# A change to a kernel

A Trainium2 kernel in raw Bass. Each change is traced through the code before it is run; then its result is given, and at the end why.

## The inputs

From the reference program:

~~~python
D_MODEL = 1024
BATCH = 1
SEQ = 512
DEPTH = 1
DEC_BATCH = 8
DEC_SEQ = 4
PAST_LEN = 4096
PAGE_SIZE = 128
D_CONV = D_MODEL
CONV_WIDTH = 31
CONV_BUF = CONV_WIDTH - 1
M_HEADS = 4
D_M = 2 * D_MODEL
DV = D_M // M_HEADS
DK = DV // 2
D_QK = M_HEADS * DK
D_FF = 4 * D_MODEL
CHUNK = 128
EPS = 1e-6
FGATE_BIAS_INIT = 3.0
IN_SIZES = (D_CONV, D_CONV, D_QK, D_QK, D_M, D_M, M_HEADS, M_HEADS, D_MODEL, D_MODEL)
D_IN = sum(IN_SIZES)
kernel_name = "conformer_mlstm_gated_hybrid_step"
_drawn_inputs = setup_inputs
def setup_inputs(seed: int = 0) -> dict:
    key = jax.random.key(seed)
    ks = jax.random.split(key, 32)
    nrm = jax.random.normal
    f32 = jnp.float32
    x_prompt = nrm(ks[0], (BATCH, SEQ, D_MODEL), f32)
    x_sample = nrm(ks[1], (DEC_BATCH, DEC_SEQ, D_MODEL), f32)
    state_conv = nrm(ks[2], (DEPTH, DEC_BATCH, CONV_BUF, D_CONV), f32)
    state_C = 0.1 * nrm(ks[3], (DEPTH, DEC_BATCH, M_HEADS, DV, DK), f32)
    state_n = 0.5 * nrm(ks[4], (DEPTH, DEC_BATCH, M_HEADS, DK), f32)
    state_m = nrm(ks[5], (DEPTH, DEC_BATCH, M_HEADS), f32)
    def gain(k, n):
        return 1.0 + 0.05 * nrm(k, (DEPTH, n), f32)
    f_start = sum(IN_SIZES[:7])
    b_in = 0.02 * nrm(ks[8], (DEPTH, D_IN), f32)
    b_in = b_in.at[:, f_start:f_start + M_HEADS].add(FGATE_BIAS_INIT)
    return {
        "x_prompt": x_prompt,
        "x_sample": x_sample,
        "state_conv": state_conv,
        "state_C": state_C,
        "state_n": state_n,
        "state_m": state_m,
        "g_pre_mix": gain(ks[6], D_MODEL),
        "w_in": nrm(ks[7], (DEPTH, D_MODEL, D_IN), f32) * D_MODEL ** -0.5,
        "b_in": b_in,
        "w_dw": nrm(ks[9], (DEPTH, CONV_WIDTH, D_CONV), f32) * CONV_WIDTH ** -0.5,
        "b_dw": 0.02 * nrm(ks[10], (DEPTH, D_CONV), f32),
        "g_cln": gain(ks[11], D_CONV),
        "b_cln": 0.02 * nrm(ks[12], (DEPTH, D_CONV), f32),
        "w_conv_out": nrm(ks[13], (DEPTH, D_CONV, D_MODEL), f32) * D_CONV ** -0.5,
        "g_mh": gain(ks[14], D_M),
        "w_m_out": nrm(ks[15], (DEPTH, D_M, D_MODEL), f32) * D_M ** -0.5,
        "w_o": nrm(ks[16], (DEPTH, D_MODEL, D_MODEL), f32) * D_MODEL ** -0.5,
        "g_post_mix": gain(ks[17], D_MODEL),
        "g_pre_ff": gain(ks[18], D_MODEL),
        "w_ff1": nrm(ks[19], (DEPTH, D_MODEL, D_FF), f32) * D_MODEL ** -0.5,
        "b_ff1": 0.02 * nrm(ks[20], (DEPTH, D_FF), f32),
        "w_ff2": nrm(ks[21], (DEPTH, D_FF, D_MODEL), f32) * D_FF ** -0.5,
        "b_ff2": 0.02 * nrm(ks[22], (DEPTH, D_MODEL), f32),
        "g_post_ff": gain(ks[23], D_MODEL),
    }
def setup_inputs(seed=0):
    import zlib
    import numpy as np
    out = dict(_drawn_inputs(seed))
    spreads = {}
    factors = {'b_cln': 5.042, 'b_ff1': 4.228, 'b_ff2': 6.01}
    for name, (base, spread) in spreads.items():
        noise = np.random.default_rng([zlib.crc32(name.encode()), seed]).standard_normal(out[name].shape)
        drawn = base * np.exp(spread * noise) if base else spread * noise
        out[name] = __import__('jax').numpy.asarray(drawn.astype(out[name].dtype))
    for name, factor in factors.items():
        out[name] = (out[name] * factor).astype(out[name].dtype)
    return out
~~~

## The kernel

This version passes the check below. Parts that the changes do not touch are left out, as marked.

~~~python
import concourse.bass as bass
from concourse import mybir
from contextlib import ExitStack
P = 128
D_MODEL = 1024
KT = D_MODEL // P
SEQ = 512
DEC_B, DEC_T = 8, 4
NS = DEC_B * DEC_T
TT = SEQ + NS
HALF = TT // 2
WIDTH = 31
HIST = WIDTH - 1
SROW = HIST + DEC_T
UCOLS = HIST + SEQ + DEC_B * SROW
HEADS = 4
DV, DK = 512, 256
VT, QT = DV // P, DK // P
ST = SEQ // P
EPS = 1e-6
CHUNK = KT * P
RING = 4
C_RING = 4
HID = 16
PERHEAD = 2 * QT + 2 * VT
C_GLU = 0
C_HEAD = C_GLU + 2 * KT
C_GATE = C_HEAD + HEADS * PERHEAD
C_CONV = C_GATE + 2 * KT
C_MEM = C_CONV + KT
C_OUT = C_MEM + 2 * KT
C_FF = C_OUT + KT
PERHALF = HID + 2 * KT
N_CHUNKS = C_FF + 2 * PERHALF
USES = ["q0", "q1", "k0", "k1", "v0", "kts", "v1", "v2", "v3", "v4",
        "o0", "cu0", "cu1", "o1", "cu2", "cu3", "o2", "cu4", "cu5", "o3", "cu6", "cu7",
        "pv0", "pv1", "pv2", "pv3", "cc01", "cc23"]
USES_HEAD = len(USES) // 2
BY_CHUNK = {"q0": 0, "q1": 1, "k0": 2, "k1": 3, "v4": 7, "o0": 8, "o1": 9, "o2": 10, "o3": 11}
BY_SLOT = [[n for n in USES[s::2] if n not in BY_CHUNK] for s in range(2)]
S_HEAD = KT
S_GATE = S_HEAD + HEADS * USES_HEAD
S_CONV = S_GATE + KT
S_MEM = S_CONV + KT // 2
S_OUT = S_MEM + KT // 2
S_FF = S_OUT + KT // 2
S_HALF = HID // 2 + KT // 2
COLS = {}
# ... lines 49 to 51 left out
                  ("g_pre_ff", 8), ("b_ff1", 32), ("b_ff2", 8), ("g_post_ff", 8)):
    COLS[_name] = _at
    _at += _n
N_COLS = _at
R_NEGM, R_M, R_WINTER, R_WK, R_DEC = 0, TT, 2 * TT, 2 * TT + NS, 2 * TT + 2 * NS
N_ROW = R_DEC + DEC_B
PT_AT = [0, 512, 896, 1152, 1280]
N_PT = 1280 + NS
ST_AT = [(0, 0), (1, 0), (2, 0), (1, 384), (2, 256)]
V_TAPS = [(4, 6), (6, 9), (9, 12), (12, 14)]
C_TAPS = [(16, 18), (18, 18), (18, 20), (20, 21), (21, 23), (23, 24), (24, 26), (26, 27)]
DVE_PER_HEAD = 145
class Steps:
    def __init__(self):
        self.n, self.off = 0, 0
    def loop(self, i, per):
        self.start, self.per, self.off = self.n, per, i * per
    def leave(self, turns):
        assert self.n - self.start == self.per, (self.n - self.start, self.per)
        self.n, self.off = self.start + self.per * turns, 0
    def add(self):
        self.n += 1
        return self.off + self.n
def hybrid_layer(nc, xT, wstream, w_gates, cols, b_gates, b_v, w_dw, hist, c_in, n_in, m_in,
                 yT, conv_p, conv_s, c_p, n_p, m_p, c_s, n_s, m_s):
    f32, f32r = mybir.dt.float32, mybir.dt.float32r
    ALU = mybir.AluOpType
    ACT = mybir.ActivationFunctionType
    X = mybir.AxisListType.X
    rows_dram = nc.dram_tensor("head_rows", (HEADS, N_ROW), f32, kind="Internal").ap()
    ctx = ExitStack()
    with ctx:
        cursor = [4224]
        def at(name, shape, dt, where=None):
            size = 4
            for n in shape[1:]:
                size *= n
            size = (size + 31) // 32 * 32
            where_ = cursor[0] if where is None else where
            t = nc.alloc_sbuf_tensor_at(name, shape, dt, offset=where_)
            if where is None:
                cursor[0] += size
            assert max(cursor[0], where_ + size) <= 229344, (name, cursor[0])
            return t
        wraw = at("wraw", [P, 2, KT, P], f32)
        whi = at("whi", [P, RING, KT, P], f32r)
        wlo = at("wlo", [P, RING, KT, P], f32r)
# ... lines 99 to 103 left out
        causal_s = at("causal_s", [NS, DEC_B, DEC_T], f32)
        own = at("own", [NS, DEC_B], f32)
        nold = at("nold", [P, HEADS, QT, DEC_B], f32)
        nnew = at("nnew", [P, HEADS, QT, DEC_B], f32)
        npn = at("npn", [P, HEADS, QT], f32)
        eps = at("eps", [P, 1], f32)
        acol = at("acol", [P, ST + 1, HEADS], f32)
        wkcol = at("wkcol", [NS, HEADS], f32)
        mcol = at("mcol", [NS, HEADS], f32)
        xa0 = cursor[0]
        ahi = at("ahi", [P, KT, TT], f32r)
        alo = at("alo", [P, KT, TT], f32r)
        mhi = at("mhi", [P, 2 * KT, TT], f32r, xa0)
        hm0 = cursor[0]
        hm = at("hm", [P, 2 * KT, TT], f32)
        mlo = at("mlo", [P, 2 * KT, TT], f32r, hm0)
        x0 = at("x0", [P, KT, TT], f32, hm0)
        g0 = hm0 + KT * TT * 4
        wg = at("wg", [P, KT, 36], f32, g0)
# ... lines 123 to 127 left out
        y = at("y", [P, KT, TT], f32, u0)
        tmp0 = cursor[0]
        vtok = at("vtok", [P, ST + 1, DV], f32)
        pt = at("pt", [P, N_PT], f32)
        kw = at("kw", [P, ST, DK], f32)
        hs0 = cursor[0]
        hs = at("hs", [NS, DV], f32)
        kwh = at("kwh", [NS, DK], f32r, hs0)
        kwl = at("kwl", [NS, DK], f32, hs0 + DK * 4)
        kws = at("kws", [NS, DK], f32, cursor[0])
        hsq = at("hsq", [NS, DV], f32)
        qT = at("qT", [P, QT, TT], f32)
        kT = at("kT", [P, QT, TT], f32)
        hb = at("hb", [P, N_ROW], f32)
        wkp = at("wkp", [P, ST], f32)
        bv = at("bv", [P, DV], f32, cursor[0])
        hr = at("hr", [P, 2, SEQ], f32)
        sg = at("sg", [P, TT], f32, cursor[0])
        sqh = at("sqh", [P, 2, SEQ], f32)
        sqacc = at("sqacc", [P, SEQ], f32)
        rden = at("rden", [P, SEQ], f32)
        qm = at("qm", [P, QT, DEC_B * 36], f32)
        qn = at("qn", [P, QT, NS], f32)
        kn = at("kn", [P, QT, NS], f32)
        nd = at("nd", [P, QT, DEC_B], f32)
        kr = at("kr", [P, QT, DEC_B], f32)
        cst = at("cst", [P, VT, DK], f32, cursor[0])
        kst = at("kst", [96, DEC_B, DK], f32r)
        vst = at("vst", [96, DV], f32r)
        sst = at("sst", [NS, 8], f32)
        accp = at("accp", [P, 2, SEQ], f32)
        accs = at("accs", [P, 2, NS], f32)
        crg = at("crg", [P, C_RING, QT, DV], f32)
        rw = tmp0
        row = {}
        for name in ("ig", "fg", "ex", "B", "a", "M", "one"):
# ... lines 164 to 170 left out
        late = tmp0
        bhi = at("bhi", [P, KT, TT], f32r, late)
        blo = at("blo", [P, KT, TT], f32r, late + KT * TT * 4)
        hidlo = at("hidlo", [P, HID, TT], f32r, late)
        late += 2 * KT * TT * 4
        yc = at("yc", [P, KT, TT], f32, late)
        late += KT * TT * 4
        sgm = at("sgm", [P, KT, TT], f32, late)
        late += KT * TT * 4
        fr = at("fr", [P, 4, TT], f32, late)
        late += 4 * TT * 4
        sqs = at("sqs", [P, TT], f32, late)
        rst = at("rst", [P, TT], f32, late + TT * 4)
        mu = at("mu", [P, TT], f32, tmp0)
        assert late + 2 * TT * 4 <= 229344
        psum = [ctx.enter_context(nc.psum_tensor(f"product{s}", [P, 2, 512], f32)) for s in range(2)]
        side = ctx.enter_context(nc.psum_tensor("side", [P, 4, 512], f32))
        def tok(ap):
            return ap.rearrange("p (a n) -> p a n", a=2)
        def sem(name):
            return ctx.enter_context(nc.semaphore(name))
        x_in = [sem(f"x_in{s}") for s in range(KT // 2)]
        const_in, gate_in, hist_in = sem("const_in"), sem("gate_in"), sem("hist_in")
        raw_in = [sem(f"raw_in{s}") for s in range(2)]
        hb_in, bv_in, x2_in = sem("hb_in"), sem("bv_in"), sem("x2_in")
        c_loaded = [sem(f"c_loaded{s}") for s in range(C_RING)]
        c_saved = [sem(f"c_saved{s}") for s in range(C_RING)]
        rows_out, conv_saved, cst_saved, small_saved, out_saved = (sem(n) for n in (
            "rows_out", "conv_saved", "cst_saved", "small_saved", "out_saved"))
        hi_done, lo_done, chunk_done = sem("hi_done"), sem("lo_done"), sem("chunk_done")
        ready = [sem(f"ready{s}") for s in range(2)]
        drained = [sem(f"drained{s}") for s in range(2)]
        pool_step, dve_step, act_step = sem("pool_step"), sem("dve_step"), sem("act_step")
        sq_ready, sq_added, sum_ready, stat_ready = sem("sq_ready"), sem("sq_added"), sem("sum_ready"), sem("stat_ready")
        ms_ready, root_ready = sem("ms_ready"), sem("root_ready")
        tile_ready, opnd_hi, opnd_lo = sem("tile_ready"), sem("opnd_hi"), sem("opnd_lo")
        gw_hi, gw_lo, gates_ready, fx_ready, ln_ready, rex_ready, rex_done, rows_ready, rowT_ready, rowT_used = (
            sem(n) for n in ("gw_hi", "gw_lo", "gates_ready", "fx_ready", "ln_ready", "rex_ready", "rex_done",
                             "rows_ready", "rowT_ready", "rowT_used"))
        sg_ready, u_done, head_done = sem("sg_ready"), sem("u_done"), sem("head_done")
        kt_ready, kt_used = sem("kt_ready"), sem("kt_used")
        st_ready, w_diag, w_ready, pt_ready = sem("st_ready"), sem("w_diag"), sem("w_ready"), sem("pt_ready")
        expm_ready, wkp_ready, vs_hi, vs_all, kh_ready, ops_ready = (sem(n) for n in (
            "expm_ready", "wkp_ready", "vs_hi", "vs_all", "kh_ready", "ops_ready"))
        den_ready, den_abs, sden_ready, sden_abs = sem("den_ready"), sem("den_abs"), sem("sden_ready"), sem("sden_abs")
# ... lines 216 to 228 left out
        def c(name, j):
            return col[:, bass.ds(COLS[name] + j, 1)]
        def tile(buf, j, lo=0, n=TT):
            return buf[:, bass.ds(j, 1), lo:lo + n]
        def wait_filled(eng, h, name):
            s = USES.index(name) % 2
            if name in BY_CHUNK:
                eng.wait_ge(chunk_done, PERHEAD * h + (C_HEAD + BY_CHUNK[name] + 1))
            else:
                eng.wait_ge(ready[s], len(BY_SLOT[s]) * h + (BY_SLOT[s].index(name) + 1))
            return s
        def wait_drained(eng, h, name):
            n = USES.index(name)
            eng.wait_ge(drained[n % 2], USES_HEAD * h + (S_HEAD + n // 2 + 1))
        def apart(eng):
            eng.nop(nofuse=True)
        def halves(ap):
            return ap.rearrange("p a (s n) -> p (a s) n", s=2)
        def slot(s):
            return psum[s][:, :, 0:HALF]
# ... lines 249 to 261 left out
            def load(first, last):
                with sp.Fori(first, last) as i:
                    for s in range(2):
                        sp.wait_ge(lo_done, 2 * i + (s - 1))
                        sp.dma_start(wraw[:, s, :, :],
                                     stream[bass.ds(i, 1), s, :, :, :].rearrange("a p k m -> p (a k) m")).then_inc(raw_in[s], 16)
# ... lines 268 to 316 left out
            def rows_load(h):
                pool.dma_start(hb[:, :], rows_dram[bass.ds(h, 1), :].broadcast_to([P, N_ROW])).then_inc(hb_in, 16)
            def bias_load(h):
                pool.dma_start(bv[:, :], b_v[bass.ds(h, 1), :].broadcast_to([P, DV])).then_inc(bv_in, 16)
            def state_load(h, b):
                s = b % C_RING
                pool.dma_start(crg[:, s, :, :], c_in5[bass.ds(h, 1), b, :, :, :].rearrange("a p k v -> p (a k) v")).then_inc(c_loaded[s], 16)
            def state_saved(h, b):
                pool.wait_ge(c_saved[b % C_RING], 16 * (DEC_B // C_RING) * h + 16 * (b // C_RING + 1))
            def states(h):
                for b in range(DEC_B):
                    wait_drained(pool, h, f"cu{b}")
                    apart(pool)
                    s = b % C_RING
                    pool.dma_start(c_s5[bass.ds(h, 1), b, :, :, :].rearrange("a p k v -> p (a k) v"), crg[:, s, :, :]).then_inc(c_saved[s], 16)
                    if 1 <= b and b - 1 + C_RING < DEC_B:
                        state_saved(h, b - 1)
                        state_load(h, b - 1 + C_RING)
            def prompt_state(h):
                for name in ("cc01", "cc23"):
                    wait_drained(pool, h, name)
                apart(pool)
                pool.dma_start(c_p[bass.ds(h, 1), :, :, :].rearrange("a v p k -> p (a v) k"), cst[:, :, :]).then_inc(cst_saved, 16)
# ... lines 340 to 375 left out
        def _(act):
            def hi(i, per, k):
                act.wait_ge(raw_in[k % 2], 8 * per * i + 16 * (k // 2 + 1))
                if k >= RING:
                    act.wait_ge(chunk_done, per * i + (k - RING + 1))
                act.activation(whi[:, k % RING, :, :], wraw[:, k % 2, :, :], ACT.Copy).then_inc(hi_done, 1)
            def squares(n, j, src, k, depth=2):
                if not isinstance(n, int) or n >= depth:
                    act.wait_ge(sq_added, n - (depth - 1))
                if not isinstance(n, int):
                    apart(act)
                act.activation(fr[:, k:k + 1, :], src, ACT.Square).then_inc(sq_ready, 1)
            def root(n, sums, count):
                act.wait_ge(sums, count)
                act.activation(tok(rst[:, :]), side[:, 0:2, 0:HALF], ACT.Ln, bias=eps[:, :], scale=1.0 / D_MODEL).then_inc(ms_ready, 1)
                act.wait_ge(ms_ready, n)
                act.activation(rst[:, :], rst[:, :], ACT.Exp, scale=-0.5).then_inc(root_ready, 1)
            def operand(j, n, dst):
                act.wait_ge(tile_ready, n + 1)
                act.activation(tile(dst, j), fr[:, 2 + j % 2:3 + j % 2, :], ACT.Copy).then_inc(opnd_hi, 1)
            for j in range(KT):
                act.wait_ge(x_in[j // 2], 16)
# ... lines 398 to 406 left out
            act.wait_ge(gate_in, 48)
            act.activation(wghi[:, :, :], wg[:, :, :], ACT.Copy).then_inc(gw_hi, 1)
            def glu(i):
                for k in range(4):
                    hi(i, 4, k + 3)
                    if k % 2 == 0:
                        j = 2 * i + k // 2
                        act.wait_ge(chunk_done, 4 * i + k + 1)
                        if k > 0:
                            act.wait_ge(drained[1], j)
                        act.activation(halves(sg[:, :].rearrange("p (a t) -> p a t", a=1)), slot(0), ACT.Sigmoid,
                                       bias=c("b_ug", j)).then_inc(drained[0], 1)
                act.wait_ge(drained[1], 2 * i + 2)
                act.wait_ge(chunk_done, 4 * i + 4)
            glu(0)
            act.wait_ge(fx_ready, 1)
            act.activation(row["ex"][:, :], row["fg"][:, :], ACT.Abs).then_inc(act_step, 1)
            act.wait_ge(act_step, 1)
            act.activation(row["ex"][:, :], row["ex"][:, :], ACT.Exp, scale=-1.0).then_inc(act_step, 1)
            act.wait_ge(act_step, 2)
            act.activation(row["ex"][:, :], row["ex"][:, :], ACT.Ln, bias=1.0).then_inc(ln_ready, 1)
            act.wait_ge(rex_ready, 3)
            act.activation(rout[:, R_WINTER:N_ROW], rout[:, R_WINTER:N_ROW], ACT.Exp).then_inc(rex_done, 1)
            with act.Fori(1, KT // 2) as i:
                glu(i)
            act.wait_ge(rowT_ready, 1)
            for s in range(ST + 1):
                n = P if s < ST else NS
                act.activation(acol[0:n, s, :], side[0:n, 3, 4 * s:4 * s + 4], ACT.Copy).then_inc(rowT_used, 1)
            act.activation(wkcol[:, :], side[0:NS, 3, 20:24], ACT.Copy).then_inc(rowT_used, 1)
            act.activation(mcol[:, :], side[0:NS, 3, 24:28], ACT.Exp, scale=-1.0).then_inc(rowT_used, 1)
            act.wait_ge(const_in, 48)
            with act.Fori(0, HEADS) as h:
                def use(name):
                    return wait_filled(act, h, name)
                def was_drained(name):
                    wait_drained(act, h, name)
                def split(k):
                    hi(h, PERHEAD, C_HEAD + k)
# ... lines 446 to 469 left out
                was_drained("kts")
                act.activation(kwh[:, :], kws[:, :], ACT.Copy).then_inc(kh_ready, 1)
                act.wait_ge(kh_ready, h + 1)
                act.wait_ge(kl_ready, h + 1)
                apart(act)
                for q in range(3):
                    part = kwl[:, :] if q == 2 else kwh[:, :].bitcast(f32)
                    for b in range(DEC_B):
                        act.activation(kst[NS * q:NS * (q + 1), b, :], part, ACT.Copy, scale=own[:, b:b + 1]).then_inc(kst_ready, 1)
                act.wait_ge(wkp_ready, h + 1)
                for half in range(2):
# ... lines 481 to 588 left out
                def down(i, ks):
                    for k in range(4):
                        if k in ks:
                            hi(i, 4, cf + HID + k + 3)
                        if k % 2 == 1:
                            j = 2 * i + k // 2
                            if f == 0:
                                act.wait_ge(chunk_done, 4 * i + (cf + HID + k + 1))
                                act.activation(halves(tile(sgm, j)), slot(k // 2), ACT.Identity, bias=c("b_ff2", j)).then_inc(drained[k // 2], 1)
                            else:
                                act.wait_ge(drained[k // 2], i + (sf + HID // 2 + 1))
                                squares(4 * KT + j, j, tile(y, j), k // 2)
# ... lines 601 to 607 left out
        def _(dve):
            V = nc.vector
            st = Steps()
            def mark(ins):
                ins.then_inc(dve_step, 1)
                return st.add()
            def lo(i, per, k):
                dve.wait_ge(hi_done, per * i + (k + 1))
                V.tensor_tensor(wlo[:, k % RING, :, :], wraw[:, k % 2, :, :], whi[:, k % RING, :, :].bitcast(f32),
                                ALU.subtract).then_inc(lo_done, 1)
            def add_square(n, k, base=None):
                dve.wait_ge(sq_ready, n + 1)
                if base is None:
                    dve.wait_ge(sq_added, n)
                V.tensor_tensor(sqs[:, :], sqs[:, :], fr[:, k, :], ALU.add).then_inc(sq_added, 1)
            rst3 = rst[:, :].rearrange("p (a t) -> p a t", a=1)
            def operands(n, m, src, gain, dst_hi, dst_lo, between={}):
                def make(j):
                    if j >= 2:
                        dve.wait_ge(opnd_lo, m + j - 1)
                    V.scalar_tensor_tensor(fr[:, 2 + j % 2:3 + j % 2, :], tile(src, j), c(gain, j), rst3, ALU.mult,
                                           ALU.mult).then_inc(tile_ready, 1)
# ... lines 630 to 645 left out
            def glu(i):
                for k in range(4):
                    lo(i, 4, k + 3)
                    if k % 2 == 1:
                        j = 2 * i + k // 2
                        dve.wait_ge(chunk_done, 4 * i + k + 1)
                        dve.wait_ge(drained[0], j + 1)
                        V.scalar_tensor_tensor(tile(u, j, HIST, HALF), psum[1][:, 0:1, 0:HALF], c("b_ua", j),
                                               sg[:, 0:HALF].rearrange("p (a t) -> p a t", a=1), ALU.add, ALU.mult).then_inc(u_done, 1)
                        V.scalar_tensor_tensor(tile(u, j, HIST + HALF, SEQ - HALF), psum[1][:, 1:2, 0:SEQ - HALF], c("b_ua", j),
                                               sg[:, HALF:SEQ].rearrange("p (a t) -> p a t", a=1), ALU.add, ALU.mult).then_inc(u_done, 1)
                        new = tile(u, j, HIST + SEQ, DEC_B * SROW).rearrange("p a (b r) -> p (a b) r", r=SROW)[:, :, HIST:SROW]
                        V.scalar_tensor_tensor(new, psum[1][:, 1, SEQ - HALF:HALF].rearrange("p (b t) -> p b t", t=DEC_T),
                                               c("b_ua", j), sg[:, SEQ:TT].rearrange("p (b t) -> p b t", t=DEC_T),
                                               ALU.add, ALU.mult).then_inc(drained[1], 1)
# ... lines 661 to 694 left out
            dve.wait_ge(rex_done, 1)
            dve.wait_ge(dve_step, st.n)
            V.tensor_copy(row["one"][:, 0:4], row["one"][:, 4:8]).then_inc(rows_ready, 1)
            with dve.Fori(1, KT // 2) as i:
# ... lines 699 to 705 left out
            with dve.Fori(0, HEADS) as h:
                st.loop(h, DVE_PER_HEAD)
                hh = bass.ds(h, 1)
                def use(name):
                    return wait_filled(dve, h, name)
                def was_drained(name):
                    wait_drained(dve, h, name)
                def split(k):
                    lo(h, PERHEAD, C_HEAD + k)
                def taps(first, last):
                    for tap in range(first, last):
                        for q in range(2):
                            w = wdw[:, bass.ds(2 * h + q, 1), tap].rearrange("p a -> p (a)")
                            src = tile(u, 2 * h + q, tap, SEQ)
                            ssrc = tile(u, 2 * h + q, HIST + SEQ, DEC_B * SROW).rearrange("p a (b r) -> p (a b) r", r=SROW)[:, :, tap:tap + DEC_T]
                            ap, sp_ = accp[:, q:q + 1, :], accs[:, q, :].rearrange("p (b t) -> p b t", t=DEC_T)
                            for kind, (sum_, rows) in enumerate(((ap, src), (sp_, ssrc))):
                                if tap == 0:
                                    ins = V.tensor_scalar(sum_, rows, w, c("b_dw", 2 * h + q), ALU.mult, ALU.add)
                                else:
                                    dve.wait_ge(dve_step, conv_at[2 * q + kind])
                                    ins = V.scalar_tensor_tensor(sum_, rows, w, sum_, ALU.mult, ALU.add)
                                conv_at[2 * q + kind] = mark(ins)
                conv_at = [0] * 4
                split(3)
                s = use("q0")
                V.tensor_scalar(halves(qT[:, 0:1, :]), slot(s), c("b_q", 2 * h), DK ** -0.5, ALU.add, ALU.mult).then_inc(drained[s], 1)
                taps(0, 2)
                split(4)
                s = use("q1")
                V.tensor_scalar(halves(qT[:, 1:2, :]), slot(s), c("b_q", 2 * h + 1), DK ** -0.5, ALU.add, ALU.mult).then_inc(drained[s], 1)
                dve.wait_ge(hb_in, 16 * h + 16)
                for s in range(ST):
# ... lines 739 to 746 left out
                    V.tensor_tensor(qd[kk], qT[:, kk, SEQ:TT].rearrange("p (b t) -> p b t", t=DEC_T),
                                    hb[:, R_WINTER:R_WK].rearrange("p (b t) -> p b t", t=DEC_T), ALU.mult).then_inc(ops_ready, 1)
                split(5)
                dve.wait_ge(ops_ready, 5 * h + 2)
                for kk in range(QT):
                    V.tensor_tensor(qn[:, kk, :].rearrange("p (b t) -> p b t", t=DEC_T), qd[kk],
                                    nold[:, hh, kk, :].rearrange("p a (b c) -> p (a b) c", c=1).broadcast_to([P, DEC_B, DEC_T]),
                                    ALU.mult).then_inc(ops_ready, 1)
                split(6)
                taps(2, 4)
                split(7)
                was_drained("k1")
                n = 0
                for kk in range(QT):
                    n = mark(V.tensor_tensor(kn[:, kk, :], kT[:, kk, SEQ:TT], hb[:, R_WK:R_DEC], ALU.mult))
                for kk in range(QT):
                    n = mark(V.tensor_tensor(nd[:, kk, :], nold[:, hh, kk, :].rearrange("p a b -> p (a b)"), hb[:, R_DEC:N_ROW], ALU.mult))
                dve.wait_ge(dve_step, n)
                for kk in range(QT):
                    n = mark(V.tensor_reduce(kr[:, kk, :], kn[:, kk, :].rearrange("p (b t) -> p b t", t=DEC_T), X, ALU.add))
                dve.wait_ge(dve_step, n)
                for kk in range(QT):
                    V.tensor_tensor(nnew[:, hh, kk, :].rearrange("p a b -> p (a b)"), nd[:, kk, :], kr[:, kk, :], ALU.add).then_inc(nn_ready, 1)
                dve.wait_ge(bv_in, 16 * h + 16)
                for s_ in range(ST + 1):
                    s = use(f"v{s_}")
                    n_ = P if s_ < ST else NS
                    V.tensor_tensor(vtok[0:n_, s_, :], psum[s][0:n_, 0, :], bv[0:n_, :], ALU.add).then_inc(drained[s], 1)
                    if s_ == 0:
                        s = use("kts")
                        V.tensor_scalar(kws[:, :], psum[s][0:NS, 0, 0:DK], wkcol[:, hh], None, ALU.mult).then_inc(drained[s], 1)
                        dve.wait_ge(kh_ready, h + 1)
                        V.tensor_tensor(kwl[:, :], kws[:, :], kwh[:, :].bitcast(f32), ALU.subtract).then_inc(kl_ready, 1)
                    if s_ < ST:
                        taps(*V_TAPS[s_])
                split(8)
                dve.wait_ge(vs_hi, h + 1)
                V.tensor_tensor(vst[NS:2 * NS, :], vtok[0:NS, ST, :], vst[0:NS, :].bitcast(f32), ALU.subtract).then_inc(ops_ready, 1)
                taps(14, 16)
                dve.wait_ge(st_ready, 5 * h + 5)
                for s in range(ST + 1):
                    dve.wait_ge(w_ready, 8 * h + ST + s)
                    bank, at_ = ST_AT[s]
                    n_, w_ = (P, SEQ - P * s) if s < ST else (NS, NS)
                    d = pt[0:n_, PT_AT[s]:PT_AT[s] + w_]
                    V.tensor_tensor(d, d, side[0:n_, bank, at_:at_ + w_], ALU.mult).then_inc(pt_ready, 1)
                split(9)
                split(10)
                for k in range(VT):
# ... lines 796 to 802 left out
                    for b in (2 * k, 2 * k + 1):
                        s = use(f"cu{b}")
                        V.scalar_tensor_tensor(crg[:, b % C_RING, :, :], crg[:, b % C_RING, :, :], hb[:, R_DEC + b:R_DEC + b + 1],
                                               psum[s][:, :, :], ALU.mult, ALU.add).then_inc(drained[s], 1)
                        if b == 1:
                            dve.wait_ge(dve_step, n2)
                            n = mark(V.reciprocal(rden[:, :], rden[:, :]))
                            n2 = mark(V.reciprocal(sst[:, 1:2], sst[:, 0:1]))
                        else:
                            taps(*C_TAPS[b])
                dve.wait_ge(snum_ready, h + 1)
                dve.wait_ge(dve_step, n2)
                V.tensor_scalar(hs[:, :], side[0:NS, 3, :], sst[:, 1:2], None, ALU.mult).then_inc(hs_ready, 1)
                dve.wait_ge(dve_step, n)
                for k in range(VT):
                    s = use(f"pv{k}")
                    if k >= 2:
                        dve.wait_ge(hsq_ready, VT * h + (k - 1))
                    V.tensor_tensor(hr[:, k % 2, :], psum[s][:, 0, :], rden[:, :], ALU.mult).then_inc(drained[s], 1)
                    was_drained(f"pv{k}")
                    d = tile(hm, 4 * h + k, 0, SEQ)
# ... lines 824 to 833 left out
                dve.wait_ge(conv_saved, 16 * 2 * KT)
                dve.wait_ge(dve_step, conv_at[3])
                apart(dve)
                for q in range(2):
# ... lines 838 to 844 left out
                dve.wait_ge(std_ready, h + 1)
                dve.wait_ge(dve_step, m)
                apart(dve)
                for k in range(VT):
# ... lines 849 to 913 left out
            def scaled(gain, j):
                V.scalar_tensor_tensor(tile(y, j), tile(y, j), c(gain, j), rst3, ALU.mult, ALU.mult).then_inc(y_scaled, 1)
# ... lines 916 to 940 left out
                def down(i, ks):
                    for k in range(4):
                        if k in ks:
                            lo(i, 4, cf + HID + k + 3)
                        if k % 2 == 1 and f == 1:
                            s, j = k // 2, 2 * i + k // 2
                            dve.wait_ge(chunk_done, 4 * i + (cf + HID + k + 1))
                            V.tensor_tensor(halves(tile(y, j)), slot(s), halves(tile(sgm, j)), ALU.add).then_inc(drained[s], 1)
                            dve.wait_ge(sq_ready, j + (4 * KT + 1))
                            dve.wait_ge(sq_added, j + 4 * KT)
                            V.tensor_tensor(sqs[:, :], sqs[:, :], fr[:, s, :], ALU.add).then_inc(sq_added, 1)
# ... lines 952 to 963 left out
        def _(pe):
            def mm(out, lhsT, rhs, start, stop, check=False):
                return pe.matmul(out, lhsT, rhs, start=start, stop=stop, skip_group_check=check)
            def part(s, w, xhi, xlo, kt, first=True, last=True, x_at=0):
                for n, (a, b) in enumerate(((whi, xhi), (whi, xlo), (wlo, xhi))):
                    for g in range(2):
                        ins = mm(psum[s][:, g, 0:HALF], a[:, w, kt, :], b[:, x_at + kt, HALF * g:HALF * (g + 1)],
                                 first and kt == 0 and n == 0, last and kt == KT - 1 and n == 2)
                return ins
            def product(s, w, xhi, xlo, first=True, last=True, x_at=0, arrive=None):
                for kt in range(KT):
                    if arrive is not None:
                        pe.wait_ge(arrive[0], arrive[1] + kt + 1)
                    ins = part(s, w, xhi, xlo, kt, first, last, x_at)
                return ins
            def two_products(xhi, xlo, count):
                for kt in range(KT):
                    pe.wait_ge(opnd_lo, count + kt + 1)
                    for s in range(2):
                        ins = part(s, s, xhi, xlo, kt)
                        if kt == KT - 1:
                            ins.then_inc(chunk_done, 1)
            def sum_of_squares(n):
                for j in range(KT):
                    pe.wait_ge(sq_ready, n + j + 1)
                    for g in range(2):
                        ins = mm(side[:, g, 0:HALF], ones[:, :], fr[:, j % 4, HALF * g:HALF * (g + 1)], j == 0, j == KT - 1)
                    ins.then_inc(sq_added, 1)
            def ring(i, per, k):
                pe.wait_ge(lo_done, per * i + (k + 1))
                return k % RING
            def free(s, n):
                pe.wait_ge(drained[s], n)
            def column_sums(src, banks):
                for g in range(2):
                    ins = mm(side[:, banks + g, 0:HALF], ones[:, :], src[:, HALF * g:HALF * (g + 1)], True, True)
                return ins
            pe.wait_ge(pool_step, 15)
            sum_of_squares(0)
            def glu(i, k):
                s, j = k % 2, 2 * i + k // 2
                w = ring(i, 4, k)
                free(s, j)
                product(s, w, ahi, alo).then_inc(chunk_done, 1)
            ring(0, 4, 1)
            two_products(ahi, alo, 0)
# ... lines 1010 to 1020 left out
            with pe.Fori(1, KT // 2) as i:
                for k in range(4):
                    glu(i, k)
            pe.wait_ge(rows_ready, 1)
            for s in range(ST + 1):
                n_ = P if s < ST else NS
                pe.transpose(side[0:n_, 3, 4 * s:4 * s + 4], row["a"][:, P * s:P * s + n_], ident[0:4, 0:4])
            pe.transpose(side[0:NS, 3, 20:24], rout[:, R_WK:R_DEC], ident[0:4, 0:4])
            pe.transpose(side[0:NS, 3, 24:28], rout[:, R_M + SEQ:R_M + TT], ident[0:4, 0:4]).then_inc(rowT_ready, 1)
            with pe.Fori(0, HEADS) as h:
                def use(name):
                    n = USES.index(name)
                    free(n % 2, USES_HEAD * h + (S_HEAD + n // 2))
                    return n % 2
                def was_drained(name):
                    wait_drained(pe, h, name)
                def chunk(name, k):
                    w = ring(h, PERHEAD, C_HEAD + k)
                    s = use(name)
                    product(s, w, ahi, alo).then_inc(chunk_done, 1)
                for k, name in enumerate(("q0", "q1", "k0", "k1")):
                    chunk(name, k)
                def values(q, chunks):
                    s = USES.index(f"v{q}") % 2
                    n_ = P if q < ST else NS
                    n = 0
                    for kt in range(KT):
                        for a, b in ((whi, ahi), (whi, alo), (wlo, ahi)):
                            ins = mm(psum[s][0:n_, 0, P * chunks.start:P * chunks.stop].rearrange("p (c m) -> p c m", m=P),
                                     b[:, kt, P * q:P * q + n_], a[:, chunks.start:chunks.stop, kt, :], n == 0, n == 3 * KT - 1)
                            n += 1
                    return ins
                s = use("v0")
                for places in (range(0, 2), range(2, 4)):
                    for k in places:
                        ring(h, PERHEAD, C_HEAD + 4 + k)
                    ins = values(0, places)
                ins.then_inc(ready[s], 1)
                was_drained("k1")
                s = use("kts")
                for kk in range(QT):
                    ins = pe.transpose(psum[s][0:NS, 0, P * kk:P * (kk + 1)], kT[:, kk, SEQ:TT], ident[:, :])
                ins.then_inc(ready[s], 1)
                was_drained("q0")
                was_drained("q1")
                apart(pe)
                for half in range(2):
                    for q in range(2):
                        for kk in range(QT):
                            t = P * (2 * half + q)
                            ins = pe.transpose(side[:, half, DK * q + P * kk:DK * q + P * (kk + 1)], kT[:, kk, t:t + P], ident[:, :])
                    ins.then_inc(kt_ready, 1)
                for q in range(1, ST + 1):
                    s = use(f"v{q}")
                    ins = values(q, range(4))
                    if q < ST:
                        ins.then_inc(ready[s], 1)
                    else:
                        ins.then_inc(chunk_done, 4)
                pe.wait_ge(kt_used, ST * h + ST)
                apart(pe)
                for q in range(ST + 1):
                    bank, at_ = ST_AT[q]
                    n_, w_ = (P, SEQ - P * q) if q < ST else (NS, NS)
                    for kk in range(QT):
                        ins = mm(side[0:n_, bank, at_:at_ + w_], kT[:, kk, P * q:P * q + n_], qT[:, kk, P * q:P * q + w_],
                                 kk == 0, kk == QT - 1)
                    ins.then_inc(st_ready, 1)
                for k in range(VT):
# ... lines 1090 to 1103 left out
                    for b in (2 * k, 2 * k + 1):
# ... lines 1105 to 1111 left out
                        for kk in range(QT):
                            ins = mm(psum[s][:, kk, :], kst[:, b, P * kk:P * (kk + 1)], vst[:, :], True, True)
                        ins.then_inc(ready[s], 1)
                for k in range(VT):
                    s = use(f"pv{k}")
                    for q in range(ST):
                        ins = mm(psum[s][:, 0, P * q:SEQ], vtok[:, q, P * k:P * (k + 1)], pt[:, PT_AT[q]:PT_AT[q] + SEQ - P * q],
                                 q == 0, q == ST - 1)
                    ins.then_inc(ready[s], 1)
                pe.wait_ge(sden_abs, h + 1)
                for kk in range(QT):
# ... lines 1123 to 1125 left out
                for half in range(2):
                    s = use(("cc01", "cc23")[half])
                    for r in range(2):
                        for q in range(ST):
                            v = P * (2 * half + r)
                            ins = mm(psum[s][:, 0, DK * r:DK * (r + 1)], vtok[:, q, v:v + P], kw[:, q, :], q == 0, q == ST - 1)
                    ins.then_inc(ready[s], 1)
                pe.wait_ge(hsum_ready, 3 * h + 3)
                mm(side[:, 1, :], ones[:, :], sqacc[:, :], True, True).then_inc(ss_ready, 1)
                pe.wait_ge(hs_norm, h + 1)
                apart(pe)
# ... lines 1137 to 1139 left out
            def alternate(i, k, c0, s0, xhi, xlo, arrive=None):
                w = ring(i, 4, c0 + k)
                free(k % 2, 2 * i + (s0 + k // 2))
                product(k % 2, w, xhi, xlo, arrive=arrive).then_inc(chunk_done, 1)
# ... lines 1144 to 1162 left out
            def double(i, k, c0, s0, xhi, xlo, made):
                w = ring(i, 4, c0 + k)
                s = k // 2
                if k % 2 == 0:
                    free(s, i + s0)
                arrive = (made[0], made[1] + KT * k) if k < 2 else None
                product(s, w, xhi, xlo, k % 2 == 0, k % 2 == 1, KT * (k % 2), arrive).then_inc(chunk_done, 1)
# ... lines 1170 to 1197 left out
def kernel(x_prompt, x_sample, state_conv, state_C, state_n, state_m, g_pre_mix, w_in, b_in, w_dw, b_dw, g_cln, b_cln,
# ... lines 1199 to 1206 left out
    def chunks(m, rows=0):
        m = m[rows:rows + D_MODEL]
        return m.reshape(KT, P, m.shape[1] // P, P).transpose(2, 1, 0, 3)
# ... lines 1210 to 1234 left out
    ins = dict(
        xT=tokens.T.reshape(KT, P, TT).transpose(1, 0, 2), wstream=wstream, w_gates=w_gates, cols=cols, b_gates=b_gates,
        b_v=bi[o_v:o_o].reshape(HEADS, DV), w_dw=arr(w_dw)[0].T.reshape(KT, P, WIDTH).transpose(1, 0, 2),
        hist=arr(state_conv)[0].transpose(2, 0, 1).reshape(KT, P, DEC_B, HIST).transpose(1, 0, 2, 3),
        c_in=arr(state_C)[0].transpose(1, 0, 3, 2).reshape(HEADS * DEC_B, QT, P, DV).transpose(0, 2, 1, 3),
        n_in=arr(state_n)[0].reshape(DEC_B, HEADS, QT, P).transpose(3, 1, 2, 0),
# ... lines 1241 to 1245 left out
    for name, a in ins.items():
        arrays["in_" + name] = np.ascontiguousarray(a)
        aps[name] = nc.dram_tensor("in_" + name, a.shape, mybir.dt.float32, kind="ExternalInput").ap()
    for name, shape in outs.items():
        aps[name] = nc.dram_tensor("out_" + name, shape, mybir.dt.float32, kind="ExternalOutput").ap()
# ... lines 1251 to 1262 left out
~~~

## The check

Each version is built for the chip and then run in the instruction-level simulator with its race detector on. The run must end, and the outputs must be finite and agree with the reference within bounds. A version can fail by a data race, a semaphore race, a deadlock, NaN or inf, wrong values, a read of memory that it has not written, or a refusal by the build. The simulator fills memory that was never written with NaN and refuses most reads of bytes that still belong to an earlier tile.

## Change 1, to the kernel above

~~~diff
--- before.py
+++ after.py
@@ -58,9 +58,9 @@
 PT_AT = [0, 512, 896, 1152, 1280]
 N_PT = 1280 + NS
 ST_AT = [(0, 0), (1, 0), (2, 0), (1, 384), (2, 256)]
-V_TAPS = [(4, 6), (6, 9), (9, 12), (12, 14)]
-C_TAPS = [(16, 18), (18, 18), (18, 20), (20, 21), (21, 23), (23, 24), (24, 26), (26, 27)]
-DVE_PER_HEAD = 145
+V_TAPS = [(5, 8), (8, 10), (10, 13), (13, 15)]
+C_TAPS = [(18, 20), (20, 20), (20, 22), (22, 23), (23, 25), (25, 26), (26, 27), (27, 27)]
+DVE_PER_HEAD = 146
 class Steps:
     def __init__(self):
         self.n, self.off = 0, 0
@@ -110,6 +110,8 @@
         acol = at("acol", [P, ST + 1, HEADS], f32)
         wkcol = at("wkcol", [NS, HEADS], f32)
         mcol = at("mcol", [NS, HEADS], f32)
+        asmp = at("asmp", [P, KT, 2, NS], f32r, cursor[0])
+        rst = at("rst", [P, TT], f32)
         xa0 = cursor[0]
         ahi = at("ahi", [P, KT, TT], f32r)
         alo = at("alo", [P, KT, TT], f32r)
@@ -135,7 +137,6 @@
         kwh = at("kwh", [NS, DK], f32r, hs0)
         kwl = at("kwl", [NS, DK], f32, hs0 + DK * 4)
         kws = at("kws", [NS, DK], f32, cursor[0])
-        hsq = at("hsq", [NS, DV], f32)
         qT = at("qT", [P, QT, TT], f32)
         kT = at("kT", [P, QT, TT], f32)
         hb = at("hb", [P, N_ROW], f32)
@@ -151,6 +152,7 @@
         kn = at("kn", [P, QT, NS], f32)
         nd = at("nd", [P, QT, DEC_B], f32)
         kr = at("kr", [P, QT, DEC_B], f32)
+        hsq = at("hsq", [NS, DV], f32, cursor[0])
         cst = at("cst", [P, VT, DK], f32, cursor[0])
         kst = at("kst", [96, DEC_B, DK], f32r)
         vst = at("vst", [96, DV], f32r)
@@ -180,9 +182,7 @@
         fr = at("fr", [P, 4, TT], f32, late)
         late += 4 * TT * 4
         sqs = at("sqs", [P, TT], f32, late)
-        rst = at("rst", [P, TT], f32, late + TT * 4)
         mu = at("mu", [P, TT], f32, tmp0)
-        assert late + 2 * TT * 4 <= 229344
         psum = [ctx.enter_context(nc.psum_tensor(f"product{s}", [P, 2, 512], f32)) for s in range(2)]
         side = ctx.enter_context(nc.psum_tensor("side", [P, 4, 512], f32))
         def tok(ap):
@@ -203,6 +203,7 @@
         pool_step, dve_step, act_step = sem("pool_step"), sem("dve_step"), sem("act_step")
         sq_ready, sq_added, sum_ready, stat_ready = sem("sq_ready"), sem("sq_added"), sem("sum_ready"), sem("stat_ready")
         ms_ready, root_ready = sem("ms_ready"), sem("root_ready")
+        asmp_ready = sem("asmp_ready")
         tile_ready, opnd_hi, opnd_lo = sem("tile_ready"), sem("opnd_hi"), sem("opnd_lo")
         gw_hi, gw_lo, gates_ready, fx_ready, ln_ready, rex_ready, rex_done, rows_ready, rowT_ready, rowT_used = (
             sem(n) for n in ("gw_hi", "gw_lo", "gates_ready", "fx_ready", "ln_ready", "rex_ready", "rex_done",
@@ -419,6 +420,9 @@
                 act.wait_ge(drained[1], 2 * i + 2)
                 act.wait_ge(chunk_done, 4 * i + 4)
             glu(0)
+            act.wait_ge(opnd_lo, KT)
+            for q, part in enumerate((ahi, alo)):
+                act.activation(asmp[:, :, q, :], part[:, :, SEQ:TT].bitcast(f32), ACT.Copy).then_inc(asmp_ready, 1)
             act.wait_ge(fx_ready, 1)
             act.activation(row["ex"][:, :], row["fg"][:, :], ACT.Abs).then_inc(act_step, 1)
             act.wait_ge(act_step, 1)
@@ -753,7 +757,7 @@
                                     nold[:, hh, kk, :].rearrange("p a (b c) -> p (a b) c", c=1).broadcast_to([P, DEC_B, DEC_T]),
                                     ALU.mult).then_inc(ops_ready, 1)
                 split(6)
-                taps(2, 4)
+                taps(2, 5)
                 split(7)
                 was_drained("k1")
                 n = 0
@@ -770,8 +774,12 @@
                 dve.wait_ge(bv_in, 16 * h + 16)
                 for s_ in range(ST + 1):
                     s = use(f"v{s_}")
-                    n_ = P if s_ < ST else NS
-                    V.tensor_tensor(vtok[0:n_, s_, :], psum[s][0:n_, 0, :], bv[0:n_, :], ALU.add).then_inc(drained[s], 1)
+                    if s_ < ST:
+                        V.tensor_tensor(vtok[:, s_, :], psum[s][:, 0, :], bv[:, :], ALU.add).then_inc(drained[s], 1)
+                    else:
+                        n = mark(V.tensor_tensor(vtok[0:NS, ST, :], psum[s][0:NS, 0, :], bv[0:NS, :], ALU.add))
+                        dve.wait_ge(dve_step, n)
+                        V.tensor_tensor(vtok[0:NS, ST, :], psum[s][NS:2 * NS, 0, :], vtok[0:NS, ST, :], ALU.add).then_inc(drained[s], 1)
                     if s_ == 0:
                         s = use("kts")
                         V.tensor_scalar(kws[:, :], psum[s][0:NS, 0, 0:DK], wkcol[:, hh], None, ALU.mult).then_inc(drained[s], 1)
@@ -782,7 +790,7 @@
                 split(8)
                 dve.wait_ge(vs_hi, h + 1)
                 V.tensor_tensor(vst[NS:2 * NS, :], vtok[0:NS, ST, :], vst[0:NS, :].bitcast(f32), ALU.subtract).then_inc(ops_ready, 1)
-                taps(14, 16)
+                taps(15, 18)
                 dve.wait_ge(st_ready, 5 * h + 5)
                 for s in range(ST + 1):
                     dve.wait_ge(w_ready, 8 * h + ST + s)
@@ -1027,6 +1035,7 @@
                 pe.transpose(side[0:n_, 3, 4 * s:4 * s + 4], row["a"][:, P * s:P * s + n_], ident[0:4, 0:4])
             pe.transpose(side[0:NS, 3, 20:24], rout[:, R_WK:R_DEC], ident[0:4, 0:4])
             pe.transpose(side[0:NS, 3, 24:28], rout[:, R_M + SEQ:R_M + TT], ident[0:4, 0:4]).then_inc(rowT_ready, 1)
+            pe.wait_ge(asmp_ready, 2)
             with pe.Fori(0, HEADS) as h:
                 def use(name):
                     n = USES.index(name)
@@ -1042,7 +1051,7 @@
                     chunk(name, k)
                 def values(q, chunks):
                     s = USES.index(f"v{q}") % 2
-                    n_ = P if q < ST else NS
+                    n_ = P
                     n = 0
                     for kt in range(KT):
                         for a, b in ((whi, ahi), (whi, alo), (wlo, ahi)):
@@ -1072,11 +1081,13 @@
                     ins.then_inc(kt_ready, 1)
                 for q in range(1, ST + 1):
                     s = use(f"v{q}")
-                    ins = values(q, range(4))
                     if q < ST:
-                        ins.then_inc(ready[s], 1)
-                    else:
-                        ins.then_inc(chunk_done, 4)
+                        values(q, range(4)).then_inc(ready[s], 1)
+                for kt in range(KT):
+                    for a in (whi, wlo):
+                        ins = mm(psum[s][0:2 * NS, 0, :].rearrange("p (c m) -> p c m", m=P), asmp[:, kt, :, :].rearrange("p a t -> p (a t)"), a[:, :, kt, :],
+                                 kt == 0 and a is whi, kt == KT - 1 and a is wlo)
+                ins.then_inc(chunk_done, 4)
                 pe.wait_ge(kt_used, ST * h + ST)
                 apart(pe)
                 for q in range(ST + 1):
~~~

### Trace

1. Inventory of the diff.
 - Constants: `V_TAPS`, `C_TAPS` and `taps(...)` bounds move; `DVE_PER_HEAD` goes 145 to 146.
 - New `asmp` [P,8,2,32] f32r placed at `cursor[0]`; `rst` moves from the late region to just before `xa0`.
 - `hsq` leaves its place after `kws` and is placed at `cursor[0]` before `cst`.
 - The late assert goes; new semaphore `asmp_ready`.
 - ACT writes `asmp` after `glu(0)`; PE waits `asmp_ready` 2 before the head loop.
 - DVE evacuates v4 with two adds, rows 0:32 and 32:64 of PSUM.
 - PE computes v4 with `asmp` stationary and `whi`/`wlo` moving, writing 64 partitions of one slot.

2. Tap ranges. Per head: 0-2, 2-5, 5-8, 8-10, 10-13, 13-15, 15-18, 18-20, (20,20), 20-22, 22-23, 23-25, 25-26, 26-27, (27,27). They are contiguous and end at 27 as before, so the left-out taps still join. Entry b == 1 is still empty. The tap marks are unchanged in number, and the extra `mark` on v4 gives 146. Consistent.

3. v4 arithmetic on PE. `asmp[:, kt, :, :]` flattens to 64 columns: 32 of `ahi`, 32 of `alo`. Rows 0:32 get hi·whi + hi·wlo, rows 32:64 get lo·whi + lo·wlo. Their sum is the old three products plus a tiny fourth. 16 matmuls, start at kt 0 with `whi`, stop at kt 7 with `wlo`. Output is 4·128 = 512 fp32, one bank. Chunks C_HEAD+4..+7 are 20..23, ring slots 0..3, already waited for by `ring` under v0. `chunk_done` rises by 4 after the last read, as before. The slot is v4's: index 9, slot 1, taken by `use`, and `s` keeps that value after the loop because q = 4 is last. Sound.

4. DVE v4. First add reads PSUM 0:32 and `bv`; `dve.wait_ge(dve_step, n)` covers the read-after-write; second add reads PSUM start 32 and `vtok` start 0. Only one input is in PSUM and only one in SBUF, so neither the Trainium skill's VectorE rule on two SBUF inputs in different quadrants nor its limit of one PSUM tensor input is touched. `drained[s]` sits on the second add, which is the final value that readers see. Closed.

5. `asmp` against `rst`. `at` advances `cursor` only when `where is None`. So `asmp` (2048 bytes) lies under `rst` (2176 bytes). Does `asmp` overwrite `rst` too early? `act.wait_ge(opnd_lo, KT)` needs all eight low parts; each follows its `tile_ready` product that read `rst3`, so the printed readers of `rst` are finished. PE waits for both writes with `pe.wait_ge(asmp_ready, 2)`. The later `root` follows PE sums that come after the head loop in PE order; some waits there are left out. No fault visible.

6. Space. `rst` adds 2176 bytes ahead of `tmp0`; the late region loses 2176, so its end is unmoved. The head chain gains 2176 and loses 2048 for `hsq`, a net +128. Some allocations are left out, so the exact total cannot be formed; growth is small.

7. `hsq` at its new place shares bytes with `cst` and the first 2048 bytes of each `kst` row. Its uses are left out. `hs_ready` comes after DVE has consumed cu0..cu7, whose `ready` increments follow the PE reads of `kst`, so overwriting `kst` is ordered if the writer follows `hs_ready`. Its order against `cst` cannot be seen.

8. What did the old `hsq` line protect? Lines before: `kws = at("kws", [NS, DK], f32, cursor[0])` then `hsq = at("hsq", [NS, DV], f32)`. `kws` has an explicit place, so it does not advance the cursor; `hsq` reserved 2048 bytes at that same address and `kws` (1024 bytes) lived inside them. After the change the next allocation at that cursor is `qT = at("qT", [P, QT, TT], f32)`. So `kws` now covers the first 1024 bytes of `qT` in partitions 0..31: `qT[0:32, 0, 0:256]`.

9. Are both live together? Head 0: DVE writes `qT[:, 0:1, :]` at q0, all 544 columns. Later, after v0, DVE runs `V.tensor_scalar(kws[:, :], psum[s][0:NS, 0, 0:DK], wkcol[:, hh], ...)`, writing 256 floats in partitions 0..31. Afterwards PE runs `mm(side[...], kT[:, kk, ...], qT[:, kk, P * q:P * q + w_], ...)` for q = 0 with columns 0..511 and q = 1 with 128..511. These read columns 0..255 of kk = 0. Nothing rewrites `qT` between. The same holds in heads 1 to 3.

10. Is it met as a race first? `qT` then `kws`: v0 is on slot 0 and PE's `use("v0")` needs two drains of slot 0, q0 among them; DVE waits for v0 before writing `kws`, so these writes are ordered. `kws` then PE's read: v2 (index 7, slot 1) needs kts (index 5) drained, and kts is drained by the `kws` write; the score products come after v2 in PE order. The ACT read of `kws` raises `kh_ready`, which DVE waits for in the same head, and the DVE subtraction raises `kl_ready`, on which ACT waits; the next head's `qT` write is far behind. All pairs are ordered, so the detector has nothing here.

11. Effect. The sample-token operands `qd` read columns 512..543, untouched. The prompt scores for tokens 0..255 use, in 32 of 256 contraction rows, sample keys scaled by `wkcol` in place of queries. Every value is finite and written. The scores are off by a large fraction, through `pt` into the head output and `yT`.

12. Weighing. The riskiest-looking items, the `asmp`/`rst` alias and the two-step v4 drain, close. The certain fault on every schedule is `kws` overwriting part of `qT`, fully ordered and finite; the unseen `hsq`/`cst` order is only a possible fault. The forecast is a run that ends with wrong prompt outputs.

Verdict before the run: it gives wrong values (chance of passing: 3 in 100).

### Result

The version read memory that it had not written, or went out of bounds.

~~~text
RuntimeError: Attempt to read data for sbuf tensor qT_87 (id: 44) accessed memory that's potentially conflicting with
  - kws_86 (line 91, 
~~~

## Trying a fix

Steps 8 and 9 of the trace found this fault: `kws_86` lies on `qT_87` (id 44). The message reports a read of `qT`, stopped because its bytes now conflict with `kws`. Line 91, beside `kws_86`, is the shared `alloc_sbuf_tensor_at` call in `at`. The message is cut after it.

~~~diff
--- before.py
+++ after.py
@@ -137,5 +137,4 @@
         kwh = at("kwh", [NS, DK], f32r, hs0)
         kwl = at("kwl", [NS, DK], f32, hs0 + DK * 4)
-        kws = at("kws", [NS, DK], f32, cursor[0])
         qT = at("qT", [P, QT, TT], f32)
         kT = at("kT", [P, QT, TT], f32)
@@ -154,4 +153,5 @@
         kr = at("kr", [P, QT, DEC_B], f32)
         hsq = at("hsq", [NS, DV], f32, cursor[0])
+        kws = at("kws", [NS, DK], f32, cursor[0] + VT * DK * 4)
         cst = at("cst", [P, VT, DK], f32, cursor[0])
         kst = at("kst", [96, DEC_B, DK], f32r)
~~~

`kws` now covers exactly `kst[0:32, 4, :]`, past `cst` and `hsq`, so `qT` survives and no space is added. ACT writes `kst` only after `kh_ready` and `kl_ready`, when both reads of `kws` are finished. DVE writes the next head's `kws` after consuming every `cu`, hence after PE read `kst`. The remaining risks are the unseen order of `hsq` against `cst`, the `rst` alias and the space total, which left-out lines decide. A pass is likely. Chance of passing: 80 in 100.

The patched version passed the check.

The run confirms that `kws` over `qT` was the fault; the patched version was not run on a chip. The patch cures it: `kws` gets bytes inside `kst`, where the waits already printed order every use. It adds no wait and no space, and gives up no part of the change. The pass shows no fault from the `hsq`/`cst` order or the `rst` alias, but does not prove the left-out lines that decide them.

## Why change 1 failed

The deciding rule is the check's own: most reads of bytes that still belong to an earlier tile are refused. Before the change, the space that `hsq` reserved kept `qT` clear of the pinned `kws`. The read refused is likely the score matmul for q = 0, kk = 0.

By the code a chip would be harmed too: the scores would take scaled sample keys for queries (not run).

The trace in hindsight. Steps 8 and 9 reached the cause, in the right partitions and columns. The error is in step 12. Step 10's "the detector has nothing here" holds for races, since the pairs it lists are ordered, and step 11's "Every value is finite and written" is not contradicted by the message; but step 12 passed from there to a run that ends with wrong values. That assumed that the only checks on an overlapped buffer are races and the final comparison. The printed check says that the simulator "refuses most reads of bytes that still belong to an earlier tile". Step 9 had already set down exactly such a read. By the code the first one is in head 0, long before outputs are compared.

A smaller slip is in step 7: `hsq` is [NS, DV], so it shares bytes with `kst` only in partitions 0 to 31, not in all 96 rows. The possible `hsq`/`cst` fault named there stands in the patched version too, since `hsq` keeps that place, and no fault was reported.

To carry over. When an allocation that advances a cursor is moved, check every buffer pinned at the same address just before it, and which tensor now begins there. If a read then meets bytes last written under another tensor's name, this simulator refuses most such reads, even when all accesses are ordered.
